# Deferring the GLA low-half split by one head, over the two-slot head buffer, in the schedule and vector stream

A Trainium2 kernel in raw Bass, reviewed for correctness before it was run.

## The reference

~~~python
import jax, jax.numpy as jnp
from jax import lax
import numpy as np
D_MODEL = 1024
BATCH = 1
SEQ = 512
DEPTH = 2
CHUNK = 64
ROPE_THETA = 10000.0
EPS = 1e-6
NEG = -1e30
N_BRANCH = 3
A_HEADS = 8
A_KV_HEADS = 2
A_HEAD_DIM = 64
A_WINDOW = 128
A_WIN_CHUNKS = A_WINDOW // CHUNK
A_WIDTH = A_HEADS * A_HEAD_DIM
A_KV_WIDTH = A_KV_HEADS * A_HEAD_DIM
B_HEADS = 4
B_KEY_DIM = 64
B_VAL_DIM = 128
B_GATE_RANK = 16
B_GATE_TAU = 16.0
B_KW = B_HEADS * B_KEY_DIM
B_WIDTH = B_HEADS * B_VAL_DIM
C_HEADS = 8
C_Q_RANK = 256
C_KV_RANK = 128
C_NOPE = 64
C_ROPE = 32
C_V = 64
C_WIDTH = C_HEADS * C_V
Q_BLOCK = 128
IN_SIZES = (
    A_WIDTH, A_KV_WIDTH, A_KV_WIDTH, A_WIDTH,
    B_KW, B_KW, B_WIDTH, B_GATE_RANK, B_WIDTH,
    C_Q_RANK, C_KV_RANK, C_ROPE, C_WIDTH,
    N_BRANCH * D_MODEL,
)
IN_WIDTH = sum(IN_SIZES)
kernel_name = "hybrid_swa_gla_mla_gated_merge"
def rmsnorm(x, g):
    xf = x.astype(jnp.float32)
    y = xf * lax.rsqrt(jnp.mean(xf * xf, axis=-1, keepdims=True) + EPS)
    return (y * g.astype(jnp.float32)).astype(x.dtype)
def rope_tables(seq, dim):
    pos = jnp.arange(seq, dtype=jnp.float32)
    inv = ROPE_THETA ** (-jnp.arange(0, dim, 2, dtype=jnp.float32) / dim)
    ang = pos[:, None] * inv[None, :]
    return jnp.cos(ang), jnp.sin(ang)
def apply_rope(x, cos, sin):
    half = x.shape[-1] // 2
    xf = x.astype(jnp.float32)
    x1, x2 = xf[..., :half], xf[..., half:]
    c = cos[None, :, None, :]
    s = sin[None, :, None, :]
    return jnp.concatenate([x1 * c - x2 * s, x2 * c + x1 * s], axis=-1).astype(x.dtype)
def split_cols(u):
    outs = []
    off = 0
    for n in IN_SIZES:
        outs.append(u[..., off:off + n])
        off += n
    return outs
def swa_sink_attention(q, k, v, sinks):
    B, S = q.shape[0], q.shape[1]
    nC = S // CHUNK
    G = A_HEADS // A_KV_HEADS
    pad = A_WIN_CHUNKS - 1
    qc = q.reshape(B, nC, CHUNK, A_KV_HEADS, G, A_HEAD_DIM)
    kc = k.reshape(B, nC, CHUNK, A_KV_HEADS, A_HEAD_DIM)
    vc = v.reshape(B, nC, CHUNK, A_KV_HEADS, A_HEAD_DIM)
    padw = ((0, 0), (pad, 0), (0, 0), (0, 0), (0, 0))
    kp = jnp.pad(kc, padw)
    vp = jnp.pad(vc, padw)
    kband = jnp.concatenate([kp[:, j:j + nC] for j in range(A_WIN_CHUNKS)], axis=2)
    vband = jnp.concatenate([vp[:, j:j + nC] for j in range(A_WIN_CHUNKS)], axis=2)
    key_chunk = jnp.arange(nC)[:, None] - pad + jnp.repeat(jnp.arange(A_WIN_CHUNKS), CHUNK)[None, :]
    valid = key_chunk >= 0
    s = jnp.einsum('bcqhgd,bckhd->bchgqk', qc, kband).astype(jnp.float32) * (A_HEAD_DIM ** -0.5)
    s = jnp.where(valid[None, :, None, None, None, :], s, NEG)
    sink = jnp.broadcast_to(sinks.astype(jnp.float32).reshape(A_KV_HEADS, G)[None, None, :, :, None, None],
                            s.shape[:-1] + (1,))
    p = jax.nn.softmax(jnp.concatenate([s, sink], axis=-1), axis=-1)[..., :-1].astype(v.dtype)
    o = jnp.einsum('bchgqk,bckhd->bcqhgd', p, vband)
    return o.reshape(B, S, A_WIDTH)
def gla_chunk_readout(q, k, v, log_a):
    B, S = q.shape[0], q.shape[1]
    nC = S // CHUNK
    out_dtype = v.dtype
    qf = q.astype(jnp.float32).reshape(B, nC, CHUNK, B_HEADS, B_KEY_DIM) * (B_KEY_DIM ** -0.5)
    kf = k.astype(jnp.float32).reshape(B, nC, CHUNK, B_HEADS, B_KEY_DIM)
    vf = v.astype(jnp.float32).reshape(B, nC, CHUNK, B_HEADS, B_VAL_DIM)
    g = jnp.cumsum(log_a.astype(jnp.float32).reshape(B, nC, CHUNK, B_HEADS, B_KEY_DIM), axis=2)
    g_end = g[:, :, -1]
    k_dec = kf * jnp.exp(g_end[:, :, None] - g)
    dS = jnp.einsum('bcthk,bcthv->bchkv', k_dec, vf)
    def step(state, inp):
        decay, ds = inp
        new = decay[..., None] * state + ds
        return new, new
    init = jnp.zeros((B, B_HEADS, B_KEY_DIM, B_VAL_DIM), jnp.float32)
    _, S_all = lax.scan(step, init, (jnp.moveaxis(jnp.exp(g_end), 1, 0), jnp.moveaxis(dS, 1, 0)))
    S_all = jnp.moveaxis(S_all, 0, 1)
    o = jnp.einsum('bcthk,bchkv->bcthv', qf, S_all)
    return o.reshape(B, S, B_HEADS, B_VAL_DIM).astype(out_dtype)
def mla_attention(q_nope, q_rope, k_nope, k_rope, v):
    B, S = q_nope.shape[0], q_nope.shape[1]
    nQ = S // Q_BLOCK
    scale = (C_NOPE + C_ROPE) ** -0.5
    key_chunk = jnp.arange(S) // CHUNK
    qn = jnp.moveaxis(q_nope.reshape(B, nQ, Q_BLOCK, C_HEADS, C_NOPE), 1, 0)
    qr = jnp.moveaxis(q_rope.reshape(B, nQ, Q_BLOCK, C_HEADS, C_ROPE), 1, 0)
    def block(args):
        i, qn_b, qr_b = args
        s = (jnp.einsum('bqhd,bkhd->bhqk', qn_b, k_nope).astype(jnp.float32)
             + jnp.einsum('bqhd,bkd->bhqk', qr_b, k_rope).astype(jnp.float32)) * scale
        q_chunk = (i * Q_BLOCK + jnp.arange(Q_BLOCK)) // CHUNK
        mask = key_chunk[None, :] <= q_chunk[:, None]
        s = jnp.where(mask[None, None], s, NEG)
        p = jax.nn.softmax(s, axis=-1).astype(v.dtype)
        return jnp.einsum('bhqk,bkhd->bqhd', p, v)
    out = lax.map(block, (jnp.arange(nQ), qn, qr))
    return jnp.moveaxis(out, 0, 1).reshape(B, S, C_WIDTH)
def hybrid_layer(x, norm_g, w_in, a_sinks, w_oa, w_alpha, b_alpha, b_head_g, w_ob,
                 cq_g, w_uq, ckv_g, w_ukv, w_oc, w_out, cos_a, sin_a, cos_c, sin_c):
    B, S, _ = x.shape
    h = rmsnorm(x, norm_g)
    (qa, ka, va, ga, qb, kb, vb, ab, gb, cq, ckv, kr, gc, mg) = split_cols(h @ w_in)
    qa = apply_rope(qa.reshape(B, S, A_HEADS, A_HEAD_DIM), cos_a, sin_a)
    ka = apply_rope(ka.reshape(B, S, A_KV_HEADS, A_HEAD_DIM), cos_a, sin_a)
    va = va.reshape(B, S, A_KV_HEADS, A_HEAD_DIM)
    ya = swa_sink_attention(qa, ka, va, a_sinks) * jax.nn.silu(ga)
    za = ya @ w_oa
    log_a = jax.nn.log_sigmoid((ab @ w_alpha + b_alpha).astype(jnp.float32)) / B_GATE_TAU
    yb = gla_chunk_readout(qb.reshape(B, S, B_HEADS, B_KEY_DIM), kb.reshape(B, S, B_HEADS, B_KEY_DIM),
                           vb.reshape(B, S, B_HEADS, B_VAL_DIM), log_a.reshape(B, S, B_HEADS, B_KEY_DIM))
    yb = rmsnorm(yb, b_head_g).reshape(B, S, B_WIDTH) * jax.nn.silu(gb)
    zb = yb @ w_ob
    q_c = (rmsnorm(cq, cq_g) @ w_uq).reshape(B, S, C_HEADS, C_NOPE + C_ROPE)
    q_nope = q_c[..., :C_NOPE]
    q_rope = apply_rope(q_c[..., C_NOPE:], cos_c, sin_c)
    kv = (rmsnorm(ckv, ckv_g) @ w_ukv).reshape(B, S, C_HEADS, C_NOPE + C_V)
    k_nope, v_c = kv[..., :C_NOPE], kv[..., C_NOPE:]
    k_rope = apply_rope(kr[:, :, None, :], cos_c, sin_c)[:, :, 0]
    yc = mla_attention(q_nope, q_rope, k_nope, k_rope, v_c) * jax.nn.silu(gc)
    zc = yc @ w_oc
    m = jax.nn.sigmoid(mg).reshape(B, S, N_BRANCH, D_MODEL)
    y = m[:, :, 0] * za + m[:, :, 1] * zb + m[:, :, 2] * zc
    return x + y @ w_out
def setup_inputs(seed: int = 0) -> dict:
    key = jax.random.key(seed)
    ks = jax.random.split(key, 18)
    f32 = jnp.float32
    def nrm(k, shape, scale):
        return jax.random.normal(k, shape, f32) * scale
    return {
        "x": nrm(ks[0], (BATCH, SEQ, D_MODEL), 1.0),
        "norm_g": 1.0 + nrm(ks[1], (DEPTH, D_MODEL), 0.02),
        "w_in": nrm(ks[2], (DEPTH, D_MODEL, IN_WIDTH), D_MODEL ** -0.5),
        "a_sinks": nrm(ks[3], (DEPTH, A_HEADS), 0.5),
        "w_oa": nrm(ks[4], (DEPTH, A_WIDTH, D_MODEL), A_WIDTH ** -0.5),
        "w_alpha": nrm(ks[5], (DEPTH, B_GATE_RANK, B_KW), B_GATE_RANK ** -0.5),
        "b_alpha": nrm(ks[6], (DEPTH, B_KW), 0.1),
        "b_head_g": 1.0 + nrm(ks[7], (DEPTH, B_VAL_DIM), 0.02),
        "w_ob": nrm(ks[8], (DEPTH, B_WIDTH, D_MODEL), B_WIDTH ** -0.5),
        "cq_g": 1.0 + nrm(ks[9], (DEPTH, C_Q_RANK), 0.02),
        "w_uq": nrm(ks[10], (DEPTH, C_Q_RANK, C_HEADS * (C_NOPE + C_ROPE)), C_Q_RANK ** -0.5),
        "ckv_g": 1.0 + nrm(ks[11], (DEPTH, C_KV_RANK), 0.02),
        "w_ukv": nrm(ks[12], (DEPTH, C_KV_RANK, C_HEADS * (C_NOPE + C_V)), C_KV_RANK ** -0.5),
        "w_oc": nrm(ks[13], (DEPTH, C_WIDTH, D_MODEL), C_WIDTH ** -0.5),
        "w_out": nrm(ks[14], (DEPTH, D_MODEL, D_MODEL), D_MODEL ** -0.5),
        "final_g": 1.0 + nrm(ks[15], (D_MODEL,), 0.02),
    }
def reference(x, norm_g, w_in, a_sinks, w_oa, w_alpha, b_alpha, b_head_g, w_ob,
              cq_g, w_uq, ckv_g, w_ukv, w_oc, w_out, final_g):
    S = x.shape[1]
    cos_a, sin_a = rope_tables(S, A_HEAD_DIM)
    cos_c, sin_c = rope_tables(S, C_ROPE)
    for l in range(DEPTH):
        x = hybrid_layer(x, norm_g[l], w_in[l], a_sinks[l], w_oa[l], w_alpha[l], b_alpha[l], b_head_g[l], w_ob[l],
                         cq_g[l], w_uq[l], ckv_g[l], w_ukv[l], w_oc[l], w_out[l], cos_a, sin_a, cos_c, sin_c)
    return rmsnorm(x, final_g)
_drawn_inputs = setup_inputs
def setup_inputs(seed=0):
    import zlib
    import numpy as np
    out = dict(_drawn_inputs(seed))
    spreads = {}
    factors = {'norm_g': 2.807,
     'a_sinks': 64.0,
     'b_alpha': 2.679,
     'b_head_g': 6.168,
     'cq_g': 8.0,
     'ckv_g': 8.0,
     'final_g': 8.214}
    for name, (base, spread) in spreads.items():
        noise = np.random.default_rng([zlib.crc32(name.encode()), seed]).standard_normal(out[name].shape)
        drawn = base * np.exp(spread * noise) if base else spread * noise
        out[name] = __import__('jax').numpy.asarray(drawn.astype(out[name].dtype))
    for name, factor in factors.items():
        out[name] = (out[name] * factor).astype(out[name].dtype)
    return out
~~~

## The kernel before

This version passed the check below.

Parts that the change does not touch are left out, as marked.

~~~python
from contextlib import ExitStack
import numpy as np
import concourse.bass as bass
from concourse import mybir
F32 = mybir.dt.float32
F32R = mybir.dt.float32r
ALU = mybir.AluOpType
ACT = mybir.ActivationFunctionType
AX_X = mybir.AxisListType.X
DEPTH, D, S, CHUNK, P = 2, 1024, 512, 64, 128
EPS, NEG = 1e-6, -1e30
KT = D // P
TT = S // P
NC = S // CHUNK
A_HEADS, A_KV, A_DH = 8, 2, 64
GROUP = A_HEADS // A_KV
B_HEADS, B_DK, B_DV, B_RANK, B_TAU = 4, 64, 128, 16, 16.0
C_HEADS, C_QR, C_KVR, C_NOPE, C_ROPE, C_V = 8, 256, 128, 64, 32, 64
C_DH = C_NOPE + C_ROPE
A_SCALE, C_SCALE = A_DH ** -0.5, C_DH ** -0.5
BR = 512 // P
PX = 0
PC = [1, 2, 7]
PN1 = [3, 4, 5, 6]
PQA = [8, 9, 13, 14]
PQB = [10, 17]
PN2 = [11, 12, 15, 16]
PG = [18, 34, 53]
PM = [22, 38, 57]
PO = [30, 49, 65]
PUKV, PUQ = 46, 47
PW = 69
PIECES = 77
RAW = HL = 3
LATE = 2
WARM = 7
def outputs_of(p):
    if p in PN1 or p in PN2:
        return 0
    if any(o <= p < o + 4 for o in PO):
        return 2
    return {PUKV: 8, PUQ: 3, PUQ + 1: 3}.get(p, 1)
def first_output(p):
    return sum(outputs_of(q) for q in range(p))
def act_reads(p, o):
    return (p == PUKV and o % 2 == 0) or (p, o) == (PUQ, 2) or p == PUQ + 1
def by_act(r):
    return sum(first_output(p) + o < r for p in (PUKV, PUQ, PUQ + 1) for o in range(outputs_of(p)) if act_reads(p, o))
def by_dve(r):
    return r - by_act(r)
def emptied_by(r):
    by_scalar = by_act(r + 1) > by_act(r)
    return not by_scalar, by_scalar
def signals_before(p):
    return sum(max(outputs_of(q), 1) for q in range(p))
def gate_index(p):
    for b in range(3):
        if PG[b] <= p < PG[b] + 4:
            return b, p - PG[b]
        if PM[b] <= p < PM[b] + 8:
            return b, 4 + p - PM[b]
    return None
def make_schedule():
    todo = [("begin", 0)]
    def piece(*ps):
        for p in ps:
            for q in range(4):
                todo.append(("quarter", 4 * p + q))
    def half(p, n):
        todo.extend(("quarter", 4 * p + 2 * n + q) for q in range(2))
    def step(*names):
        for name, i in names:
            todo.append((name, i))
    piece(PX, PC[0], PC[1])
    step(("rms", 0))
    half(PN1[0], 0)
    step(("early", 0))
    half(PN1[0], 1)
    half(PN1[1], 0)
    step(("rstd_nat", 0), ("lat_sum", 0))
    half(PN1[1], 1)
    half(PN1[2], 0)
    step(("rope_k", 0))
    half(PN1[2], 1)
    piece(PN1[3])
    half(PC[2], 0)
    step(("turn_ab", 0))
    half(PC[2], 1)
    step(("gla_gate", 0))
    q = 4 * PQA[0]
    step(("quarter", q), ("quarter", q + 1), ("quarter", q + 2), ("gla_gate", 1), ("quarter", q + 3))
    q = 4 * PQA[1]
    step(("quarter", q), ("quarter", q + 1), ("gla_decay", 0), ("quarter", q + 2), ("gla_decay", 1), ("k_dec", 0),
         ("quarter", q + 3), ("gla_end", 0))
    half(PQB[0], 0)
    step(("latent", 0))
    half(PQB[0], 1)
    half(PN2[0], 0)
    step(("latent_norm", 0), ("latent_hi", 0))
    half(PN2[0], 1)
    step(("latent", 1))
    half(PN2[1], 0)
    step(("latent_lo", 0))
    half(PN2[1], 1)
    step(("latent_norm", 1), ("latent_hi", 1))
    piece(PQA[2])
    step(("latent_lo", 1))
    piece(PQA[3], PN2[2], PN2[3], PQB[1])
    g, m = PG[0], PM[0]
    piece(g)
    step(("tanh", 0), ("gla_state", 0))
    piece(g + 1)
    step(("tanh", 1), ("silu", 0))
    half(g + 2, 0)
    step(("gla_read", 0))
    half(g + 2, 1)
    step(("tanh", 2), ("silu", 1), ("gla_sum", 0))
    piece(g + 3)
    step(("tanh", 3), ("silu", 2), ("gla_norm", 0))
    half(m, 0)
    step(("silu", 3))
    half(m, 1)
    step(("tanh", 4), ("gla_turn", 0))
    for k in range(B_HEADS):
        half(m + 1 + k // 2, k % 2)
        if k % 2:
            step(("tanh", 5 + k // 2))
        step(("gla_out", k), ("gla_hi", k), ("gla_lo", k))
    for j in range(3, 8):
        piece(m + j)
        step(("tanh", 4 + j))
    def quarters(n):
        for _ in range(min(n, len(fill))):
            q = fill.pop(0)
            todo.append(("quarter", q))
            g = gate_index(q // 4)
            if q % 4 == 3 and g is not None:
                b, j = g
                todo.append(("tanh", 12 * b + j))
                if 1 <= j <= BR and (b, j) != (2, BR):
                    todo.append(("silu", BR * b + j - 1))
                if (b, j) == (2, BR - 1):
                    todo.append(("silu", BR * b + j))
    fill = [4 * p + q for p in [*range(PO[0], PO[0] + 4), *range(PG[1], PG[1] + 12)] for q in range(4)]
    na = TT * A_KV
    quarters(28)
    for s in range(na + 3):
        y, last = divmod(s - 3, A_KV)
        if s >= 3:
            todo.append(("value_a", s - 3))
        if 2 <= s < na + 2:
            todo.append(("turn", s - 2))
        if s < na:
            todo.append(("score_a", s))
        quarters(1)
        if y >= 1 and last == 0:
            todo.append(("y_lo", y - 1))
        quarters(1)
        if y >= 0 and last:
            todo.append(("y_hi", y))
        quarters(1)
        if s < na:
            todo.append(("divide", s))
    quarters(len(fill))
    todo.append(("y_lo", TT - 1))
    piece(PUKV, PUQ, PUQ + 1, *range(PO[1], PO[1] + 4))
    fill = [4 * p + q for p in range(PG[2], PG[2] + 12) for q in range(4)]
    quarters(8)
    for y in range(2 * TT):
        qt = y // 2
        todo.append(("score_c", y))
        if y > 0:
            todo.append(("value_c", y - 1))
        quarters(1)
        todo.append(("divide_c", y))
        quarters(1)
        if y > 0 and y % 2 == 0:
            todo.append(("y_hi", TT + qt - 1))
        quarters((1, 1, 2, 3)[qt])
        if y > 0 and y % 2 == 0:
            todo.append(("y_lo", TT + qt - 1))
        todo.append(("turn_c", y))
        quarters(1)
    todo.append(("value_c", 2 * TT - 1))
    quarters(1)
    todo.append(("y_hi", 2 * TT - 1))
    quarters(len(fill) - 1)
    todo.append(("y_lo", 2 * TT - 1))
    quarters(1)
    piece(*range(PO[2], PO[2] + 4), *range(PW, PW + KT - 1))
    for q in range(4):
        step(("quarter", 4 * (PIECES - 1) + q), ("split_x", 2 * q), ("split_x", 2 * q + 1))
    return todo
SCHEDULE = make_schedule()
AUX = [s for s in SCHEDULE if s[0] in ("rms", "rstd_nat", "gla_gate", "gla_decay", "gla_end", "latent", "turn_ab")]
HEAD_ORDER = (0, 2, 1, 3)
G_X, G_BH, G_CQ, G_CKV, SINKS = 0, 8, 9, 11, 12
PARAMS = 20
IDENT, LATER, MEMBER = 0, 128, 256
K_TABLE = 258
CONSTS = 258 + 2 * TT * C_ROPE // 2
class Signal:
    def __init__(self, ctx, nc, name, per_layer, before=0):
        self.sem = ctx.enter_context(nc.semaphore(name))
        self.per_layer, self.before = per_layer, before
    def at(self, layer, n):
        assert n > 0 or self.before > 0, "a wait on a register's value needs it above zero"
        return layer * self.per_layer + (self.before + max(n, 1 - self.before))
def build_hybrid_trunk(nc, x_t, pieces, params, alpha, tables, consts, final_g, out_t, k_rope_dram):
    with ExitStack() as ctx:
        def sb(name, shape, dt=F32):
            return ctx.enter_context(nc.sbuf_tensor(name, shape, dt))
        def sig(name, per_layer, before=0):
            return Signal(ctx, nc, name, per_layer, before)
        xt = sb("xt", [P, KT, S])
        act_hi = sb("act_hi", [P, KT, S], F32R)
        act_lo = sb("act_lo", [P, KT, S], F32R)
        raw = sb("raw", [P, RAW, 1024])
        w_hi = sb("w_hi", [P, HL, 1024], F32R)
        w_lo = sb("w_lo", [P, HL, 1024], F32R)
        gates = sb("gates", [P, 12, S])
        merged = sb("merged", [P, KT, S])
        y_hi = sb("y_hi", [P, BR, S], F32R)
        y_lo = sb("y_lo", [P, BR, S], F32R)
        bank_g = sb("bank_g", [P, 4096])
        bank_a = sb("bank_a", [P, 6144])
        lat_hi = sb("lat_hi", [P, 3, S], F32R)
        lat_lo = sb("lat_lo", [P, 3, S], F32R)
        rope = sb("rope", [P, 4, S])
        rstd = sb("rstd", [P, S])
        work = sb("work", [P, 7, S])
        y_pre = sb("y_pre", [P, S])
        con = sb("con", [P, CONSTS])
        par_all = sb("par_all", [P, DEPTH, PARAMS])
        alpha_all = sb("alpha_all", [P, DEPTH, B_HEADS * B_DK])
        fin_g = sb("fin_g", [P, KT])
        ones_r = sb("ones_r", [P, P], F32R)
        eps = sb("eps", [P, 1])
        rstd_nat = sb("rstd_nat", [P, TT])
# ... lines 240 to 280 left out
        ring = [ctx.enter_context(nc.psum_tensor(f"ring{i}", [P, S], F32)) for i in range(3)]
        quad = ctx.enter_context(nc.psum_tensor("nat", [P, 4, S], F32))
        nat = [quad[:, i, :] for i in range(4)]
        aux = ctx.enter_context(nc.psum_tensor("aux", [P, S], F32))
# ... lines 285 to 300 left out
        ACT_TILES = 4
# ... lines 302 to 320 left out
        read_done, read_sq, head_sum = sig("read_done", 4), sig("read_sq", 4), sig("head_sum", 4)
        head_std, head_nat, head_turned = sig("head_std", 1), sig("head_nat", 4), sig("head_turned", B_HEADS)
        y_pre_set, y_hi_set, y_lo_set = sig("y_pre_set", B_HEADS), sig("y_hi_set", 12), sig("y_lo_set", 12)
        gate_tanh, silu_set = sig("gate_tanh", 36), sig("silu_set", 12)
        n_steps = TT * A_KV + TT * C_HEADS
# ... lines 326 to 339 left out
        DVE_TILES, HALF = 6, S // 2
# ... lines 341 to 344 left out
        NA = TT * A_KV
        LN_EXP, SQRT = "natural_log_exp_and_others", "sqrt_and_others"
        SETUP = 16 * 4
# ... lines 348 to 396 left out
        def _(pe):
            def project(layer, quarter):
# ... lines 399 to 417 left out
                for n in range(lo, hi):
# ... lines 419 to 468 left out
                    elif p in PO and n == 0:
                        pe.wait_ge(y_lo_set.sem, y_lo_set.at(layer, BR * (PO.index(p) + 1)))
                    for i, (stationary, moving) in enumerate(ops):
                        mm = pe.matmul(dst, stationary, moving, start=start and i == 0, stop=stop and i == 2)
# ... lines 473 to 535 left out
            for layer in range(DEPTH):
                u = 0
                for name, i in SCHEDULE:
# ... lines 539 to 588 left out
                    elif name == "gla_state":
                        pe.wait_ge(v_b_set.sem, v_b_set.at(layer, TT))
                        for t in range(TT):
                            for j in range(B_HEADS // 2):
                                for c, h in ((c, 2 * j + r) for c in range(2) for r in range(2)):
                                    rows = slice(CHUNK * c, CHUNK * (c + 1))
# ... lines 595 to 618 left out
                    elif name == "score_a":
                        if i % A_KV:
                            continue
                        qt = i // A_KV
                        ready, n = (y_pre_set, B_HEADS) if i == 0 else (exp_done, i)
                        pe.wait_ge(ready.sem, ready.at(layer, n))
                        if i == 0:
# ... lines 626 to 698 left out
        def _(act):
# ... lines 700 to 742 left out
            for layer in range(DEPTH):
                u = 0
                for name, i in SCHEDULE:
# ... lines 746 to 807 left out
                    elif name == "turn_ab":
# ... lines 809 to 812 left out
                        nc.scalar.activation(k_rot, aux[0:C_ROPE, :], ACT.Copy).then_inc(aux_free.sem, 1)
                    elif name == "tanh":
                        b, j = divmod(i, 12)
                        p = PG[b] + j if j < 4 else PM[b] + j - 4
# ... lines 817 to 850 left out
                    elif name == "gla_norm":
# ... lines 852 to 855 left out
                        nc.scalar.activation(head_rs, head_ln, ACT.Exp, scale=-0.5).then_inc(rough_set.sem, 1)
                    elif name == "gla_hi":
                        h = HEAD_ORDER[i]
                        act.wait_ge(y_pre_set.sem, y_pre_set.at(layer, i + 1))
# ... lines 860 to 923 left out
        def _(dve):
# ... lines 925 to 954 left out
            def gate_branch(layer, i):
                dve.wait_ge(silu_set.sem, silu_set.at(layer, BR * (2 + i // TT)))
                if i > 0:
                    dve.wait_ge(y_lo_set.sem, y_lo_set.at(layer, BR + i))
                ts = slice((i % TT) * P, (i % TT + 1) * P)
                return nc.vector.tensor_tensor(y_pre[:, :].rearrange("p (f n) -> p f n", f=BR),
# ... lines 961 to 1039 left out
            for layer in range(DEPTH):
                u = 0
                for name, i in SCHEDULE:
# ... lines 1043 to 1050 left out
                        nc.vector.memset(v_as[0:64, 0, :], 0.0).then_inc(v_cleared.sem, 1)
                    elif name == "rms":
                        refine(layer, u, 0, rstd[:, :], D).then_inc(rstd_set.sem, 1)
                        dve.wait_ge(rstd_set.sem, rstd_set.at(layer, 1))
                        dve.wait_ge(setup_loaded.sem, SETUP)
                        nc.vector.tensor_tensor(cos_r, rope[:, 0, :], rstd[:, :], ALU.mult).then_inc(rope_scaled.sem, 1)
                        nc.vector.tensor_tensor(sin_r, rope[:, 1, :], rstd[:, :], ALU.mult).then_inc(rope_scaled.sem, 1)
                    elif name == "early":
                        dve.wait_ge(rope_scaled.sem, rope_scaled.at(layer, 2))
                        evacuated(layer, PX)
                        rx, lower, upper = ring[first_output(PX) % 3], slice(0, 64), slice(64, 128)
                        nc.vector.tensor_tensor(work[lower, 0, :], rx[lower, :], cos_r[lower, :], ALU.mult)
                        nc.vector.tensor_tensor(work[lower, 1, :], rx[upper, :], sin_r[upper, :], ALU.mult)
                        nc.vector.tensor_tensor(work[lower, 2, :], rx[upper, :], cos_r[upper, :], ALU.mult)
                        nc.vector.tensor_tensor(work[lower, 3, :], rx[lower, :], sin_r[lower, :],
                                                ALU.mult).then_inc(proj_free.sem, 1)
                        for n in range(2):
                            evacuated(layer, PC[n])
                            nc.vector.tensor_tensor(latent[:, n, :], ring[first_output(PC[n]) % 3][:, :], rstd[:, :],
                                                    ALU.mult).then_inc(proj_free.sem, 1)
                    elif name == "lat_sum":
                        dve.wait_ge(lat_sq.sem, lat_sq.at(layer, 2))
                        nc.vector.tensor_tensor(sq_sum, sq[0], sq[1], ALU.add).then_inc(lat_acc.sem, 1)
                    elif name == "rope_k":
                        dve.wait_ge(proj_free.sem, proj_free.at(layer, by_dve(first_output(PX) + 1)))
                        for g in range(A_KV):
                            rows = slice(32 * g, 32 * g + 32)
                            nc.vector.tensor_tensor(k_a[64 * g:64 * g + 32, :], work[rows, 0, :], work[rows, 1, :],
                                                    ALU.subtract).then_inc(rope_out.sem, 1)
                            nc.vector.tensor_tensor(k_a[64 * g + 32:64 * g + 64, :], work[rows, 2, :], work[rows, 3, :],
                                                    ALU.add).then_inc(rope_out.sem, 1)
                    elif name == "k_dec":
                        dve.wait_ge(aux_free.sem, aux_free.at(layer, AUX.index(("gla_decay", 1)) + 1))
                        for t in range(TT):
                            dve.wait_ge(v_a_set.sem, v_a_set.at(layer, t + 1))
                            nc.vector.scalar_tensor_tensor(k_dec[:, t, :], nat[t][:, 0:256], rstd_nat[:, t:t + 1],
                                                           dec[:, t, :], ALU.mult, ALU.mult).then_inc(k_dec_set.sem, 1)
                    elif name == "rstd_nat":
                        dve.wait_ge(aux_ready.sem, aux_ready.at(layer, u + 1))
                        nc.vector.tensor_copy(rstd_nat[:, :], aux[:, :].rearrange("p (t n) -> p t n", t=TT)[:, :, 0]
                                              ).then_inc(aux_free.sem, 1)
                    elif name == "gla_gate":
                        if i == 1:
                            for n, squares in enumerate((sq_sum, sq[0])):
                                dve.wait_ge(lat_sq_hi.sem, lat_sq_hi.at(layer, n + 1))
                                nc.vector.tensor_tensor(lat_lo[:, 2 * n, :], squares, lat_hi[:, 2 * n, :].bitcast(F32),
                                                        ALU.subtract).then_inc(lat_sq_lo.sem, 1)
                        dve.wait_ge(gla_soft.sem, gla_soft.at(layer, 3 * i + 3))
                        nc.vector.scalar_tensor_tensor(
                            log_a[:, 2 * i:2 * i + 2, :].rearrange("p t n -> p (t n)"), aux[:, :], 0.0,
                            soft[:, 2 * i:2 * i + 2, :].rearrange("p t n -> p (t n)"), ALU.min,
                            ALU.subtract).then_inc(aux_free.sem, 1)
                    elif name == "latent_norm":
                        refine(layer, AUX.index(("latent", i)), 1 + i, lat_rstd, (C_QR, C_KVR)[i]).then_inc(lat_rs.sem, 1)
                        dve.wait_ge(lat_rs.sem, lat_rs.at(layer, i + 1))
                        for n in ((0, 1), (2,))[i]:
                            col = G_CQ + n
                            nc.vector.scalar_tensor_tensor(latent[:, n, :], latent[:, n, :], par_all[:, layer, col:col + 1],
                                                           lat_rstd, ALU.mult, ALU.mult).then_inc(lat_norm.sem, 1)
                    elif name == "latent_lo":
                        for n in ((0, 1), (2,))[i]:
                            dve.wait_ge(lat_hi_set.sem, lat_hi_set.at(layer, n + 1))
                            nc.vector.tensor_tensor(lat_lo[:, n, :], latent[:, n, :], lat_hi[:, n, :].bitcast(F32),
                                                    ALU.subtract).then_inc(lat_lo_set.sem, 1)
                    elif name == "gla_state":
                        dve.wait_ge(state_in.sem, state_in.at(layer, TT))
                        dve.wait_ge(aux_free.sem, aux_free.at(layer, AUX.index(("gla_end", 0)) + 1))
                        for c in range(NC):
                            for j in range(2):
                                col = c // 4 * 256 + j * P
                                new = nat[2 * (c // 2 % 2) + c % 2][:, col:col + P]
                                if c == 0:
                                    nc.vector.tensor_copy(state[:, 0, j, :], new).then_inc(state_set.sem, 1)
                                else:
                                    dve.wait_ge(state_set.sem, state_set.at(layer, 2 * (c - 1) + j + 1))
                                    nc.vector.scalar_tensor_tensor(
                                        state[:, c, j, :], state[:, c - 1, j, :], decay[:, j * NC + c:j * NC + c + 1],
                                        new, ALU.mult, ALU.add).then_inc(state_set.sem, 1)
                    elif name == "gla_sum":
                        for k, b in enumerate(HEAD_ORDER):
                            dve.wait_ge(read_sq.sem, read_sq.at(layer, k + 1))
                            nc.vector.tensor_reduce(head_ss[:, 4 * b:4 * b + 4], o_sq[b].rearrange("p (a n) -> p a n", a=4),
                                                    AX_X, ALU.add).then_inc(head_sum.sem, 1)
                    elif name == "gla_norm":
                        dve.wait_ge(rough_set.sem, rough_set.at(layer, 4))
                        nc.vector.tensor_tensor(head_tmp, head_rs, head_rs, ALU.mult).then_inc(newton.sem, 1)
                        dve.wait_ge(newton.sem, newton.at(layer, 7))
                        nc.vector.scalar_tensor_tensor(head_tmp, head_ss, B_DV * EPS, head_tmp, ALU.add,
                                                       ALU.mult).then_inc(newton.sem, 1)
                        dve.wait_ge(newton.sem, newton.at(layer, 8))
                        nc.vector.tensor_scalar(head_tmp, head_tmp, -0.5 / B_DV, 1.5, ALU.mult, ALU.add).then_inc(newton.sem, 1)
                        dve.wait_ge(newton.sem, newton.at(layer, 9))
                        nc.vector.tensor_tensor(head_rs, head_tmp, head_rs, ALU.mult).then_inc(head_std.sem, 1)
                        dve.wait_ge(head_std.sem, head_std.at(layer, 1))
                        dve.wait_ge(q_placed.sem, q_placed.at(layer, 256))
                        for b in HEAD_ORDER:
                            nc.vector.tensor_tensor(o_nat[b].rearrange("p (a n) -> p a n", a=4),
                                                    nat[b].rearrange("p (a n) -> p a n", a=4),
                                                    head_rs[:, 4 * b:4 * b + 4].unsqueeze(2).broadcast_to([P, 4, P]),
                                                    ALU.mult).then_inc(head_nat.sem, 1)
                    elif name == "silu":
                        b, j = divmod(i, BR)
                        dve.wait_ge(gate_tanh.sem, gate_tanh.at(layer, 12 * b + j + 1))
                        nc.vector.scalar_tensor_tensor(gates[:, j, :], gates[:, 8 + j, :], 1.0, gates[:, j, :], ALU.add,
                                                       ALU.mult).then_inc(silu_set.sem, 1)
                    elif name == "gla_out":
                        h = HEAD_ORDER[i]
                        dve.wait_ge(head_turned.sem, head_turned.at(layer, i + 1))
                        if i == 0:
                            dve.wait_ge(silu_set.sem, silu_set.at(layer, BR))
                        nc.vector.scalar_tensor_tensor(work[:, 4 + i % 2, :], nat[h][:, :], par_all[:, layer, G_BH:G_BH + 1],
                                                       gates[:, h, :], ALU.mult, ALU.mult).then_inc(y_pre_set.sem, 1)
                    elif name == "gla_lo":
                        h = HEAD_ORDER[i]
                        dve.wait_ge(y_hi_set.sem, y_hi_set.at(layer, i + 1))
                        nc.vector.tensor_tensor(y_lo[:, h, :], work[:, 4 + i % 2, :], y_hi[:, h, :].bitcast(F32),
                                                ALU.subtract).then_inc(y_lo_set.sem, 1)
                    elif name == "score_a":
                        qt, h = divmod(i, A_KV)
                        par2 = i % 2
                        dve.wait_ge(scores_done.sem, scores_done.at(layer, i + 1))
                        sc = nat[par2].rearrange("p (h n) -> p h n", h=GROUP)
                        if qt == 0:
                            nc.vector.memset(sc[0:64, :, 0:64], NEG).then_inc(masked.sem, 1)
                            dve.wait_ge(masked.sem, masked.at(layer, i + 1))
                        nc.vector.tensor_reduce(top[:, par2, :], sc, AX_X, ALU.max, negate=True).then_inc(top_set.sem, 1)
                        dve.wait_ge(top_set.sem, top_set.at(layer, 2 * i + 1))
                        heads = slice(h * GROUP, (h + 1) * GROUP)
                        nc.vector.scalar_tensor_tensor(neg_top[:, par2, :], top[:, par2, :], A_SCALE,
                                                       neg_sink[:, heads], ALU.mult, ALU.min).then_inc(top_set.sem, 1)
                        dve.wait_ge(top_set.sem, top_set.at(layer, 2 * i + 2))
                        nc.vector.tensor_tensor(sink_in[:, par2, :], neg_top[:, par2, :], neg_sink[:, heads],
                                                ALU.subtract).then_inc(neg_top_set.sem, 1)
                    elif name == "score_c":
                        n, par2 = (i // 2 + 1) * P, i % 2
                        dve.wait_ge(scores_done.sem, scores_done.at(layer, NA + 4 * i + 4))
                        nc.vector.memset(quad[0:64, :, n - 64:n], NEG).then_inc(masked.sem, 1)
                        dve.wait_ge(masked.sem, masked.at(layer, A_KV + i + 1))
                        for k in range(2):
                            pair = slice(2 * k, 2 * k + 2)
                            nc.vector.tensor_reduce(top[:, par2, pair], quad[:, pair, 0:n], AX_X, ALU.max,
                                                    negate=True).then_inc(top_set.sem, 1)
                            dve.wait_ge(top_set.sem, top_set.at(layer, 2 * NA + 2 * i + k + 1))
                            nc.vector.tensor_scalar(neg_top[:, par2, pair], top[:, par2, pair], C_SCALE, None,
                                                    ALU.mult).then_inc(neg_top_set.sem, 1)
                    elif name == "divide":
                        qt, h = divmod(i, A_KV)
                        dve.wait_ge(exp_done.sem, exp_done.at(layer, i + 1))
                        heads = slice(h * GROUP, (h + 1) * GROUP)
                        nc.vector.tensor_tensor(recip[:, heads], sums[:, qt, heads], sink_exp[:, qt, heads],
                                                ALU.add).then_inc(denom_set.sem, 1)
                        dve.wait_ge(denom_set.sem, denom_set.at(layer, 2 * i + 1))
                        nc.vector.reciprocal(recip[:, heads], recip[:, heads]).then_inc(denom_set.sem, 1)
                        dve.wait_ge(denom_set.sem, denom_set.at(layer, 2 * i + 2))
                        p4 = prob[i % 3].rearrange("p (h n) -> p h n", h=GROUP)
                        nc.vector.tensor_tensor(p4, p4, recip[:, heads].unsqueeze(2).broadcast_to([P, GROUP, P]),
                                                ALU.mult).then_inc(divided.sem, 1)
                    elif name == "divide_c":
                        qt, g = divmod(i, 2)
                        n = (qt + 1) * P
                        for k in range(2):
                            h = 4 * g + 2 * k
                            dve.wait_ge(exp_done.sem, exp_done.at(layer, NA + 4 * i + 2 * k + 2))
                            nc.vector.reciprocal(recip[:, h:h + 2], sums[:, qt, h:h + 2]).then_inc(denom_set.sem, 1)
                            dve.wait_ge(denom_set.sem, denom_set.at(layer, 2 * NA + 2 * i + k + 1))
                            for r in range(2):
                                tile = prob_c[2 * k + r][:, 0:n]
                                nc.vector.tensor_scalar(tile, tile, recip[:, h + r:h + r + 1], None,
                                                        ALU.mult).then_inc(divided.sem, 1)
                    elif name == "y_lo":
                        ts = slice((i % TT) * P, (i % TT + 1) * P)
                        pre = y_pre[:, :].rearrange("p (f n) -> p f n", f=BR)
                        dve.wait_ge(y_hi_set.sem, y_hi_set.at(layer, BR + i + 1))
                        nc.vector.tensor_tensor(y_lo[:, :, ts], pre, y_hi[:, :, ts].bitcast(F32),
                                                ALU.subtract).then_inc(y_lo_set.sem, 1)
                    elif name == "value_a" and i % A_KV == A_KV - 1:
                        dve.wait_ge(value_done.sem, value_done.at(layer, i + 1))
                        gate_branch(layer, i // A_KV).then_inc(o_read.sem, 1)
                    elif name == "value_c" and i % 2:
                        dve.wait_ge(value_done.sem, value_done.at(layer, NA + i + 1))
                        gate_branch(layer, TT + i // 2).then_inc(o_read.sem, 1)
                    elif name == "quarter" and i % 4 == 1:
                        if (layer, i) != (0, 1):
                            split_lo(layer, i // 4 + 2)
                    elif name == "quarter" and i % 4 == 3:
                        p = i // 4
                        res = ring[first_output(p) % 3][:, :]
                        g = gate_index(p)
                        if g is not None:
                            b, j = g
                            evacuated(layer, p)
                            if j >= 8:
                                dve.wait_ge(silu_set.sem, silu_set.at(layer, BR * b + j - 8 + 1))
                            nc.vector.scalar_tensor_tensor(gates[:, j, :], res, 0.5, rstd[:, :], ALU.mult,
                                                           ALU.mult).then_inc(proj_free.sem, 1)
                        elif p in (PQA[1], PQA[3]):
                            n = PQA.index(p) // 2
                            evacuated(layer, p)
                            ra, rb = (ring[first_output(q) % 3][:, :] for q in PQA[2 * n:2 * n + 2])
                            if n == 1:
                                dve.wait_ge(q_placed.sem, q_placed.at(layer, 128))
                            nc.vector.tensor_tensor(work[:, 0, :], ra, cos_r, ALU.mult)
                            nc.vector.tensor_tensor(work[:, 3, :], ra, sin_r, ALU.mult).then_inc(proj_free.sem, 1)
                            nc.vector.tensor_tensor(work[:, 1, :], rb, sin_r, ALU.mult)
                            nc.vector.tensor_tensor(work[:, 2, :], rb, cos_r, ALU.mult).then_inc(proj_free.sem, 1)
                            dve.wait_ge(proj_free.sem, proj_free.at(layer, by_dve(first_output(p) + 1)))
                            nc.vector.tensor_tensor(work[:, 4, :], work[:, 0, :], work[:, 1, :],
                                                    ALU.subtract).then_inc(rope_out.sem, 1)
                            nc.vector.tensor_tensor(work[:, 5, :], work[:, 2, :], work[:, 3, :],
                                                    ALU.add).then_inc(rope_out.sem, 1)
                        elif p == PN1[3]:
                            evacuated(layer, p)
                            dve.wait_ge(aux_free.sem, aux_free.at(layer, AUX.index(("rstd_nat", 0)) + 1))
                            for t in range(TT):
                                nc.vector.tensor_scalar(k_ab[:, t, :], nat[t][:, 384:432], rstd_nat[:, t:t + 1], None,
                                                        ALU.mult).then_inc(k_ab_set.sem, 1)
                            dve.wait_ge(k_ab_set.sem, k_ab_set.at(layer, TT))
                            k1, k2 = k_ab[:, :, 0:16], k_ab[:, :, 16:32]
                            for n, (k, table) in enumerate(((k1, k_cos), (k2, k_sin), (k2, k_cos), (k1, k_sin))):
                                nc.vector.tensor_tensor(k_prod[:, n, :, :], k, table, ALU.mult).then_inc(k_ab_prod.sem, 1)
                            dve.wait_ge(k_ab_prod.sem, k_ab_prod.at(layer, 4))
# ... lines 1272 to 1379 left out
def rotary_tables():
    out = np.zeros((P, 4, S), np.float32)
    pos = np.arange(S, dtype=np.float32)
    for n, dim in enumerate((A_DH, C_ROPE)):
# ... lines 1384 to 1386 left out
        out[:, 2 * n] = np.tile(np.cos(ang), (reps, 1))
        out[:, 2 * n + 1] = np.tile(np.sin(ang), (reps, 1))
# ... lines 1389 to 1401 left out
def kernel(x, norm_g, w_in, a_sinks, w_oa, w_alpha, b_alpha, b_head_g, w_ob, cq_g, w_uq, ckv_g, w_ukv, w_oc, w_out,
# ... lines 1403 to 1425 left out
    aps = [nc.dram_tensor(name, a.shape, mybir.dt.from_np(a.dtype), kind="ExternalInput").ap()
           for name, a in arrays.items()]
    out_t = nc.dram_tensor("out_t", (P, KT, S), F32, kind="ExternalOutput").ap()
    k_rope_dram = nc.dram_tensor("k_rope_dram", (C_ROPE, S), F32, kind="Internal").ap()
# ... lines 1430 to 1434 left out
~~~

## The change

After each GLA head is gated, the scalar engine rounds it into `y_hi` and the vector engine subtracts to form `y_lo`. The change moves each head's subtraction behind the next head's `gla_out`, so the vector engine no longer waits at once for the scalar engine's rounding. The last head's subtraction goes into the middle of merge-gate piece `m + 3`. The two slots `work[:, 4 + i % 2, :]` now hold two live heads, so `gla_out` waits on `y_lo_set` from the third head on, before it reuses a slot.

~~~diff
--- before.py
+++ after.py
@@ -124,10 +124,16 @@
     for k in range(B_HEADS):
         half(m + 1 + k // 2, k % 2)
         if k % 2:
             step(("tanh", 5 + k // 2))
-        step(("gla_out", k), ("gla_hi", k), ("gla_lo", k))
-    for j in range(3, 8):
+        step(("gla_out", k), ("gla_hi", k))
+        if k > 0:
+            step(("gla_lo", k - 1))
+    half(m + 3, 0)
+    step(("gla_lo", B_HEADS - 1))
+    half(m + 3, 1)
+    step(("tanh", 7))
+    for j in range(4, 8):
         piece(m + j)
         step(("tanh", 4 + j))
     def quarters(n):
         for _ in range(min(n, len(fill))):
@@ -1157,8 +1163,10 @@
                         h = HEAD_ORDER[i]
                         dve.wait_ge(head_turned.sem, head_turned.at(layer, i + 1))
                         if i == 0:
                             dve.wait_ge(silu_set.sem, silu_set.at(layer, BR))
+                        elif i >= 2:
+                            dve.wait_ge(y_lo_set.sem, y_lo_set.at(layer, i - 1))
                         nc.vector.scalar_tensor_tensor(work[:, 4 + i % 2, :], nat[h][:, :], par_all[:, layer, G_BH:G_BH + 1],
                                                        gates[:, h, :], ALU.mult, ALU.mult).then_inc(y_pre_set.sem, 1)
                     elif name == "gla_lo":
                         h = HEAD_ORDER[i]
~~~

## The check

The check is the build for the chip, then a run in the instruction-level simulator with its race detector on. The run must end, and the outputs must be finite and agree with the reference within bounds. The ways it can end:

A. it passes
B. a data race: two accesses to the same memory (SBUF, PSUM or DRAM) that nothing orders, a PSUM bank conflict among them
C. a semaphore race: a wait that different increments can meet, or an increment or clear that is not ordered with a wait and can change what the wait sees
D. deadlock or hang: instructions wait on each other for ever, whether the build finds the cycle, the simulator stops, or the run times out
E. NaN or inf turns up in an output or on the way
F. wrong values: finite, but they differ from the reference by more than the check allows
G. a read of memory that was never written or still holds another tile's data, or an access out of bounds
H. the build refuses the kernel: no space, an operand or instruction that the hardware rules do not allow, or a check of the builder such as low-precision accumulation
I. the chip stops the program with an error

## The review, before the run

**New order on the vector engine.** The loop gives out0; out1, lo0; out2, lo1; out3, lo2. Then come quarters 0 and 1 of piece `m + 3`, lo3, quarters 2 and 3, and tanh 7. Each `gla_lo` appears exactly once. Piece `m + 3` still gets its four quarters in order, and `range(4, 8)` covers the remaining pieces.

**Slot reuse in `work[:, 4 + i % 2, :]`, the place of least trust.**
- out0 and out2 share slot 4; out1 and out3 share slot 5.
- Each slot has one writer (`gla_out` on DVE) and two readers: `gla_hi` on ACT and `gla_lo` on DVE.
- out2 waits for `y_lo_set.at(layer, i - 1)`, which is count 1, so lo0 is done. lo0 itself waited for `y_hi_set.at(layer, 1)`, so ACT's read of slot 4 is also done.
- out3 waits for count 2, so lo1 and hi1 are done. Both readers of each slot are therefore ordered before the overwrite.
- lo(k-1) runs after out(k), but they touch opposite slots.
- out0 and out1 need no new wait. The earlier users of slots 4 and 5 are the rope outputs and their placement DMAs, which `q_placed` at 256 in `gla_norm` covers.

**Read after write.** lo(k) follows out(k) through `y_pre_set`, ACT's `gla_hi` and `y_hi_set.at(layer, i + 1)`. Deferring it by one head leaves that chain whole.

**Counts.**
- `y_lo_set` has `per_layer` 12: four `gla_lo` plus eight `y_lo`. That total is unchanged.
- In layer 1 the new waits ask for 13 and 14, which are the first two `gla_lo` increments of that layer. Layer 0 cannot supply them, because it ends at 12.
- All increments come from one in-order engine, and the new n is at least 1, so the assertion in `at` holds.
- The order of `y_pre_set` and `y_hi_set` increments is unchanged.

**Deadlock.**
- Each new or moved wait refers to an earlier schedule item. out2 needs lo0 from trip k = 1; out3 needs lo1 from trip k = 2.
- lo3 needs hi3, which needs only out3. Both precede piece `m + 3`.
- DVE reaches `split_lo` of piece `m + 5` at quarter 1 before lo3. ACT's share of that piece comes before hi3 in its stream, so it is not held up by lo3.
- No shown PE wait in this stretch depends on a `gla_lo`. The next PE use is `PO[0]`.

**Consumers of `y_hi` and `y_lo`.**
- PE waits for `y_lo_set.at(layer, BR * (PO.index(p) + 1))`, count 4 for the first output projection. That is lo3, and DVE order puts lo0 to lo2 before it. lo3 is still scheduled well before `PO[0]`.
- The later ACT `y_hi` steps that overwrite `y_hi` need `y_pre` from `gate_branch`, which DVE runs after lo3.

**PSUM banks.** `gla_out` still reads `nat[h]` after `head_turned`. The first `score_a` still waits for `y_pre_set` at `B_HEADS`. `gla_lo` reads no PSUM, so deferring it extends no bank's lifetime.

**Gates.** Piece `m + 3` evacuates to `gates[:, 7, :]`. `gla_out` reads gates 0 to 3, so there is no overlap. The tanh sequence stays 4, 5, 6, 7, 8 and so on, which keeps `gate_tanh` counts aligned. tanh 7 still follows quarter 3 of its piece.

**Schedule-derived tables.** `AUX` filters names that were not moved, so its indices are unchanged.

**Shapes and numerics.** Every operand, dtype and expression is the same. Only order and one wait changed, so values are identical.

**What remains.** Some aliases of `work` lie in omitted lines. A later ACT write that follows a DVE score signal would still come after lo3, because lo3 precedes every attention step in the DVE stream.

Chances: A 94%, B 2.5%, C 0.5%, D 1.5%, E 0.2%, F 0.8%, G 0.2%, H 0.2%, I 0.1%.

Forecast: A.

## The result

The version passed the check. It also gave the right result on a Trainium2 chip.

## An earlier try

An earlier version of this change failed with a data race:

~~~text
RaceCondition: Single-core race (core 0)
WRITE(work) without proper synchronization with prior op READ(work) which is DVE instruction #158, but this WRITE is only synchronized with DVE instructions through #155.
Prior Instruction I-7593 : DVE TensorTensor wait:S[y_hi_set]>=1 out=[dt.float32r@y_lo_set:[[2048, 128], [1, 512]]] in=[dt.float32@work_set+2048:[[3584, 128], [1, 512]], dt.float32@y_hi_set:[[2048, 128], [1, 512]]] op=AluOpType.subtract  update:S[y_lo_set]++1
Current Instruction I-7597 : DVE TensorScalarPtr wait:S[head_turned]>=3 out=[dt.float32@work_set+2048:[[3584, 128], [1, 512]]] in=[dt.float32@nat_set+512:[[2048, 128], [1, 512]], dt.float32@par_all_set+8:[[40, 128], [1, 1]], dt.float32@gates_set+512:[[6144, 128], [1, 512]]] op0=AluOpType.mult reverse0=False op1=AluOpType.mult reverse1=False apply_transpose=False is_tensor_scalar_addr=False is_scalar_tensor_tensor=True is_tensor_tensor_scan=False negate_second_output=False  update:S[y_pre_set]++1
~~~

From that version to this one:

~~~diff
--- before.py
+++ after.py
@@ -1158,18 +1158,20 @@
                         b, j = divmod(i, BR)
                         dve.wait_ge(gate_tanh.sem, gate_tanh.at(layer, 12 * b + j + 1))
                         nc.vector.scalar_tensor_tensor(gates[:, j, :], gates[:, 8 + j, :], 1.0, gates[:, j, :], ALU.add,
                                                        ALU.mult).then_inc(silu_set.sem, 1)
                     elif name == "gla_out":
                         h = HEAD_ORDER[i]
                         dve.wait_ge(head_turned.sem, head_turned.at(layer, i + 1))
                         if i == 0:
                             dve.wait_ge(silu_set.sem, silu_set.at(layer, BR))
+                        elif i >= 2:
+                            dve.wait_ge(y_lo_set.sem, y_lo_set.at(layer, i - 1))
                         nc.vector.scalar_tensor_tensor(work[:, 4 + i % 2, :], nat[h][:, :], par_all[:, layer, G_BH:G_BH + 1],
                                                        gates[:, h, :], ALU.mult, ALU.mult).then_inc(y_pre_set.sem, 1)
                     elif name == "gla_lo":
                         h = HEAD_ORDER[i]
                         dve.wait_ge(y_hi_set.sem, y_hi_set.at(layer, i + 1))
                         nc.vector.tensor_tensor(y_lo[:, h, :], work[:, 4 + i % 2, :], y_hi[:, h, :].bitcast(F32),
                                                 ALU.subtract).then_inc(y_lo_set.sem, 1)
                     elif name == "score_a":
                         qt, h = divmod(i, A_KV)
~~~

## Which parts matter

Each of these was run through the same check:

- the change without its part at lines 128 to 129 (from `step(("gla_out", k), ("gla_hi", k), ("gla_lo", k))`) of the kernel before: passed the check
- the change without its part at lines 1161 to 1161 (from `nc.vector.scalar_tensor_tensor(work[:, 4 + i % 2, :], nat[h][:, :], pa`) of the kernel before: failed with a data race ("RaceCondition: Single-core race (core 0) / WRITE(work) without proper synchronization with prior op READ(work) which is DVE instruction #158, but this WRITE is only synchronized with DVE instructions through #155. / Prior Instruction I-7593 : DVE TensorTensor wait:S[y_hi_set]>=1 out=[dt.float32r@y_lo_set:[[2048, 128], [1, 512]]] in=[dt.float32@work_set+2048:[[3584, 128], [1, 512]], dt.float32@y_hi_set:[[2048, 128], [1, 512]]] op=AluOpType.subtract  update:S[y_lo_set]++1")

## Why

**The slot reuse is what the change puts at risk.** `work[:, 4 + i % 2, :]` has two slots, so out0 and out2 share slot 4 and out1 and out3 share slot 5. With the new schedule the vector stream runs out0, out1, lo0, out2, lo1, out3, lo2, and then lo3 inside piece `m + 3`.

**The earlier try and the left-out run agree on the cause.** Both keep the new schedule and drop the new wait, and both fail with the same report, though the left-out run's is printed only through the prior instruction. Its prior instruction waits on `S[y_hi_set]>=1` and reads `work_set+2048`, which is 4 × 512, so it is lo0 of layer 0. Its current instruction waits on `head_turned>=3` and reads `nat_set+512`, which is head 1, or `HEAD_ORDER[2]`, so it is out2. The read of slot 4 was not known to be finished when out2 overwrote it.

**Why the old order needed no wait.** There the stream was out0, lo0, out1, lo1, out2. Before out2, lo1 waited for `y_hi_set` at 2. That count needs the scalar engine's second `gla_hi`, which waits for `y_pre_set` at 2, which is out1. The detector counts synchronisation as "through" an instruction number, so knowing that out1 is done covers lo0, which precedes it. The order was a by-product of the immediate subtraction.

**What the deferral took away.** In the new order the last `gla_lo` before out2 is lo0 itself, and its wait proves only out0. The shown lines between give out0, the gate of piece `m + 1`, out1, lo0. If only these count, lo0 as #158 makes out0 #155, which is the number in "only synchronized with DVE instructions through #155". This count is an inference, since `split_lo` and other helpers are left out.

**What restores it.** The line is `dve.wait_ge(y_lo_set.sem, y_lo_set.at(layer, i - 1))` under `elif i >= 2`. For out2 the count is 1, the increment of lo0. For out3 it is 2, the increment of lo1. The scalar engine's read of the slot is covered too, because lo0 had already waited for `y_hi_set`. The report names only the vector read, which fits.

**Counts.** `y_lo_set` still rises by 12 per layer, four from `gla_lo` and eight from `y_lo`. The waits ask for 1 and 2 in layer 0 and for 13 and 14 in layer 1, so an earlier layer cannot meet them.

**Slips close by (not run).** With `i` in place of `i - 1`, out2 would wait for lo1. The waiter, out2, stands first in the vector stream, and the holder, lo1, comes after it in the same stream, so neither would run. With `i - 2`, out2 would ask for 0 and the assertion in `at` would fire. Guarding from `i >= 1` with `i - 1` would ask for 0 at out1 and fire it too.

**The late lo3.** It still precedes `PO[0]`, where the tensor engine waits for `y_lo_set` at 4. Piece `m + 3` evacuates into `gates[:, 7, :]`, which no `gla_out` reads.

**The wait without the new schedule also passed.** It then asks for counts already reached earlier in the same stream.

**Not settled.** The runs do not separate the wait of out3 from that of out2, since the report stops at out2. Whether the deferral saves time is not shown.

## On a chip

This version also gave the right result on a Trainium2 chip. How often and under what timing that was tried, nothing shown states. Whether the missing wait would have damaged data on a chip is not run. The Trainium skill's page "VectorE: DVE Perf Modes" measures stale same-engine reads after writes, but does not give the write-after-read case met here.

## The review in hindsight

The forecast of A was right. The deciding step is "out2 waits for `y_lo_set.at(layer, i - 1)`, which is count 1, so lo0 is done", followed by count 2 for out3. It named the slot reuse as the place of least trust. The earlier try and the left-out run confirm that, under the new schedule, this wait is what separates a pass from a data race.

It also closed the second reader correctly: lo0 had waited for `y_hi_set`, so the scalar engine's read of the slot is finished as well. The layer-1 values of 13 and 14 and the place of lo3 before `PO[0]` hold as written.

It did not say why the old order was safe without any such wait. The answer was in the code: lo1's wait on `y_hi_set` at 2 proved out1, and with it lo0. This is an omission, not an error in the verdict.

## What to carry to other kernels

When a read is moved later in an engine's own stream, find which wait used to prove it finished before its buffer was overwritten. It may have been the wait of a neighbouring step that has moved too. Program order on one engine did not satisfy the race detector here; a wait on the reader's own increment did. Work out that wait's count for each trip, including the first trip that reuses a slot.
